# Transformer block with retention, differential attention, feed-forward and gated embedding input

A Trainium2 kernel in Tile, and a series of changes to it. Each change is traced through the code, then its result is given.

The kernel normalises 1024 rows into transposed activations `hT`, each split into a high and a low F32R part, and multiplies them with split weights in three passes that accumulate in PSUM banks. Four retention heads run first, then eight differential-attention heads of eight query tiles each, then the branch mixing, the feed-forward layer and the gated embedding. Projections for later heads are Python generators in `queue`; `fill(n)` issues n of their steps between the attention steps and `drain()` issues the rest. Tiles with one tag share SBUF slots or PSUM banks, and the framework orders the engines from the reads and writes of each tile in code order. A read is therefore ordered behind a write only if the code has issued that write first.

## The inputs

The reference program's inputs, by name, type and shape:

~~~text
x: float32 [1, 1024, 1024]
p: float32 [1, 1, 1024, 256]
g_mix: float32 [1, 1024]
w_in: float32 [1, 1024, 8192]
lam_q1: float32 [1, 64]
lam_k1: float32 [1, 64]
lam_q2: float32 [1, 64]
lam_k2: float32 [1, 64]
g_diff_sub: float32 [1, 128]
g_ret_sub: float32 [1, 4, 256]
w_branch_diff: float32 [1, 1024, 1024]
w_branch_ret: float32 [1, 1024, 1024]
w_out: float32 [1, 1024, 1024]
g_mlp: float32 [1, 1024]
w_ff1: float32 [1, 1024, 4096]
w_ff2: float32 [1, 4096, 1024]
g_ple: float32 [1, 1024]
w_ple_gate: float32 [1, 1024, 1024]
w_ple: float32 [1, 256, 1024]
g_final: float32 [1024]
~~~

## The kernel

This version passes the check below.

~~~python
import math
from contextlib import ExitStack
import numpy as np
import concourse.bass as bass
import concourse.tile as tile
from concourse import mybir
from concourse._compat import with_exitstack
F32 = mybir.dt.float32
F32R = mybir.dt.float32r
AF = mybir.ActivationFunctionType
ALU = mybir.AluOpType
AX = mybir.AxisListType
PSUM = bass.MemoryType.PSUM
DRAM = bass.MemoryType.DRAM
P = 128
S = 1024
D = 1024
KT = D // P
ST = S // P
HALF = 512
HA = 8
HR = 4
DV = 256
DFF = 4096
DPLE = 256
EPS = 1e-6
LAM_INIT = 0.8 - 0.6 * math.exp(0.0)
C_QA, C_KA, C_VA, C_QR, C_KR, C_VR, C_GR, C_GA, C_GG = (
    0, 1024, 2048, 3072, 3584, 4096, 5120, 6144, 7168)
GAMMA = [1.0 - 2.0 ** (-5.0 - h) for h in range(HR)]
MASKED = -1e30
GATES = (1, 2, 1, 1, 1, 1, 1)
EVEN, ODD = (5, 5, 5, 6, 7, 6, 6, 8), (4, 4, 4, 4, 4, 4, 4, 4)
PLAN = (EVEN, EVEN, EVEN, ODD, EVEN, ODD, (4, 5, 5, 6, 6, 7, 7, 8), (2, 3, 4, 4, 5, 5, 5, 7))
LAST = 6
RET_FILL = (1, 4)
BANKS = {"mm": 2, "qk": 3, "sm": 2, "po": 1}
def shape_constants():
    ident = np.eye(P, dtype=np.float32)
    pos = np.arange(P, dtype=np.float64)
    ret = np.zeros((P, HR, 3, P), np.float64)
    for h in range(HR):
        g = GAMMA[h]
        ret[:, h, 0, :] = (g ** (pos + 1.0))[None, :]
        ret[:, h, 1, :] = (P ** -0.5 * g ** (P - 1.0 - pos))[None, :]
        ret[:, h, 2, :] = (pos[:, None] <= pos[None, :]) * g ** (-float(P))
    dist = 896.0 + pos[:, None] - np.arange(S, dtype=np.float64)[None, :]
    alibi = np.where(dist >= 0, -0.5 * dist, MASKED)
    return {
        "ident": ident,
        "ret_tab": np.ascontiguousarray(ret.astype(np.float32)),
        "alibi": np.ascontiguousarray(alibi.astype(np.float32)),
    }
@with_exitstack
def block_kernel(ctx: ExitStack, tc: tile.TileContext, t):
    nc = tc.nc
    count = [0]
    def uid(s):
        count[0] += 1
        return f"{s}_{count[0]}"
    big = ctx.enter_context(tc.tile_pool(name="big", bufs=1))
    small = ctx.enter_context(tc.tile_pool(name="small", bufs=1))
    pp = ctx.enter_context(tc.tile_pool(name="pp", bufs=2, space=PSUM))
    dram = ctx.enter_context(tc.tile_pool(name="dram", bufs=1, space=DRAM))
    def slot(tag, dt=F32, shape=(P, 2048), bufs=1):
        return big.tile(list(shape), dt, name=uid(tag), tag=tag, bufs=bufs)
    def bank(tag="mm"):
        return pp.tile([P, HALF], F32, name=uid(tag), tag=tag, bufs=BANKS[tag])
    yr_d = dram.tile([P, KT, S], F32, name="yr_d")
    ya_d = dram.tile([P, KT, S], F32, name="ya_d")
    gt_d = dram.tile([P, 16, S], F32, name="gt_d")
    ident = small.tile([P, P], F32, name="ident")
    eps = small.tile([P, 1], F32, name="eps")
    mhalf = small.tile([P, 8], F32, name="mhalf")
    ones = small.tile([P, P], F32R, name="ones")
    gmlp = small.tile([P, KT], F32, name="gmlp")
    gple = small.tile([P, KT], F32, name="gple")
    gret = small.tile([P, KT], F32, name="gret")
    gdif = small.tile([P, 1], F32, name="gdif")
    lam2 = small.tile([P, 4], F32, name="lam2")
    neglam = small.tile([P, 1], F32, name="neglam")
    def stat(n=1):
        return small.tile([P, 8], F32, name=uid("stat"), tag="stat", bufs=16)[:, 0:n]
    def split(src, hi, lo, scale=None):
        if scale is None:
            nc.scalar.copy(out=hi, in_=src)
            nc.vector.tensor_tensor(out=lo, in0=src, in1=hi.bitcast(F32), op=ALU.subtract)
        else:
            nc.scalar.activation(out=hi, in_=src, func=AF.Copy, scale=scale)
            nc.vector.scalar_tensor_tensor(
                out=lo, in0=src, scalar=scale, in1=hi.bitcast(F32), op0=ALU.mult, op1=ALU.subtract)
    def load_w(sources, tags=None):
        hi = slot(tags[0], F32R) if tags else slot("wh", F32R, bufs=2)
        lo = slot(tags[1], F32R) if tags else slot("wl", F32R, bufs=2)
        for i, src in enumerate(sources):
            raw = raw_tile()
            nc.sync.dma_start(out=raw.rearrange("p (a n) -> p a n", n=src.shape[-1]), in_=src)
            c = slice(i * 1024, (i + 1) * 1024)
            split(raw, hi[:, c], lo[:, c])
        return hi, lo
    def raw_tile():
        return slot("raw", F32, (P, 1024), bufs=3)
    def w_block(w, c0, n, k0, k1):
        return w[k0 * P:k1 * P, c0:c0 + n].rearrange("(kt p) n -> p kt n", p=P)
    def load_cols(w, c0):
        f = lambda a: a.rearrange("p (kt n) -> p kt n", n=256)
        hi, lo = load_w([w_block(w, c0, 256, 0, 4), w_block(w, c0, 256, 4, 8)])
        return f(hi), f(lo)
    def load_qk(cq, ck):
        f = lambda a: a.rearrange("p (a kt n) -> p a kt n", a=2, n=P)
        hi, lo = load_w([w_block(w_in, ck, P, 0, KT), w_block(w_in, cq, P, 0, KT)])
        return f(hi), f(lo)
    def load_quad(w, quad, n0, tags=None):
        f = lambda a: a.rearrange("p (k n) -> p k n", k=4)
        hi, lo = load_w([w_block(w, n0, HALF, quad * 4 + k, quad * 4 + k + 2) for k in (0, 2)], tags)
        return f(hi), f(lo)
    def load_pair(w, r0, tags=None):
        f = lambda a: a.rearrange("p (k n) -> p k n", k=2)
        hi, lo = load_w([w_block(w, 0, D, r0 // P + k, r0 // P + k + 1) for k in (0, 1)], tags)
        return f(hi), f(lo)
    def act_tiles(tags):
        out = []
        it = iter(tags)
        for half in range(2):
            row = []
            for quad in range(2):
                hi = slot(next(it), F32R).rearrange("p (k s) -> p k s", k=4)
                lo = slot(next(it), F32R).rearrange("p (k s) -> p k s", k=4)
                row.append((hi, lo))
            out.append(row)
        return out
    def act_at(act, half, kt):
        hi, lo = act[half][kt // 4]
        return hi[:, kt % 4, :], lo[:, kt % 4, :]
    def t_steps(act, half, wh, wl, evac):
        ps = bank()
        for kt in range(KT):
            ah, al = act_at(act, half, kt)
            nc.tensor.matmul(out=ps, lhsT=wh(kt), rhs=ah, start=(kt == 0), stop=False)
            nc.tensor.matmul(out=ps, lhsT=wh(kt), rhs=al, start=False, stop=False)
            nc.tensor.matmul(out=ps, lhsT=wl(kt), rhs=ah, start=False, stop=(kt == KT - 1))
            if kt == KT - 1:
                evac(ps)
            if kt % 2:
                yield
    def n_steps(act, st, wh, wl, ps):
        half, o = st // 4, (st % 4) * P
        for kt in range(KT):
            ah, al = act_at(act, half, kt)
            ah, al = ah[:, o:o + P], al[:, o:o + P]
            nc.tensor.matmul(out=ps, lhsT=ah, rhs=wh(kt), start=(kt == 0), stop=False)
            nc.tensor.matmul(out=ps, lhsT=ah, rhs=wl(kt), start=False, stop=False)
            nc.tensor.matmul(out=ps, lhsT=al, rhs=wh(kt), start=False, stop=(kt == KT - 1))
            if kt % 4 == 3:
                yield
    def run(steps):
        for _ in steps:
            pass
    queue = []
    def fill(n):
        while n > 0 and queue:
            try:
                next(queue[0])
                n -= 1
            except StopIteration:
                queue.pop(0)
    def drain():
        fill(1 << 30)
    def rstd_of(ss, n):
        w = ss.shape[1]
        ms = stat(w)
        nc.vector.tensor_scalar(out=ms, in0=ss, scalar1=1.0 / n, scalar2=EPS, op0=ALU.mult, op1=ALU.add)
        r = stat(w)
        nc.gpsimd.tensor_tensor(out=r, in0=ms, in1=mhalf[:, 0:w], op=ALU.pow)
        return r
    def norm_rows(x, xn):
        ss = stat()
        nc.scalar.activation(out=xn, in_=x, func=AF.Square, accum_out=ss)
        r = rstd_of(ss, D)
        nc.vector.tensor_scalar(out=xn, in0=x, scalar1=r, scalar2=None, op0=ALU.mult)
    def norm_turn(xn, gcol, act, half, kts):
        for kt in kts:
            ps = bank("sm")
            for j in range(4):
                nc.tensor.transpose(out=ps[:, j * P:(j + 1) * P],
                                    in_=xn(half * 4 + j)[:, kt * P:(kt + 1) * P], identity=ident)
            hi, lo = act_at(act, half, kt)
            split(ps, hi, lo, scale=gcol[:, kt:kt + 1])
    def halves(tags):
        tiles = [slot(s).rearrange("p (a d) -> p a d", a=2) for s in tags]
        return lambda st: tiles[st // 2][:, st % 2, :]
    def hs(half):
        return slice(half * HALF, (half + 1) * HALF)
    x_d = t["x"][0]
    w_in = t["w_in"][0]
    T_TAGS = [f"T{i}" for i in range(8)]
    nc.sync.dma_start(out=ident, in_=t["ident"])
    nc.vector.memset(eps, EPS)
    nc.vector.memset(mhalf, -0.5)
    hT = act_tiles(T_TAGS)
    x0, xn0 = halves(("S0", "S1", "S2", "S3")), halves(("S7", "S8", "S9", "S10"))
    gbc = slot("Gb", F32, (P, D))
    def load_x0(st):
        nc.sync.dma_start(out=x0(st), in_=x_d[st * P:(st + 1) * P, :])
    def norm_st(st):
        xn = xn0(st)
        ss = stat()
        nc.scalar.activation(out=xn, in_=x0(st), func=AF.Square, accum_out=ss)
        r = rstd_of(ss, D)
        nc.vector.scalar_tensor_tensor(out=xn, in0=x0(st), scalar=r, in1=gbc, op0=ALU.mult, op1=ALU.mult)
        o = (st % 4) * P
        for quad in range(2):
            ps = bank("sm").rearrange("p (k s) -> p k s", s=P)
            for k in range(4):
                kt = quad * 4 + k
                nc.tensor.transpose(out=ps[:, k, :], in_=xn[:, kt * P:(kt + 1) * P], identity=ident)
            hi, lo = hT[st // 4][quad]
            split(ps, hi[:, :, o:o + P], lo[:, :, o:o + P])
    def load_constants():
        for dst, name in ((gmlp, "g_mlp"), (gple, "g_ple")):
            nc.sync.dma_start(out=dst, in_=t[name][0].rearrange("(k p) -> p k", p=P))
        nc.sync.dma_start(out=gret, in_=t["g_ret_sub"][0].rearrange("h (e p) -> p (h e)", p=P))
        nc.sync.dma_start(out=gdif, in_=t["g_diff_sub"][0].rearrange("(k p) -> p k", p=P))
        nc.vector.tensor_scalar(out=gdif, in0=gdif, scalar1=1.0 - LAM_INIT, scalar2=None, op0=ALU.mult)
        onesf = slot("S11")
        lamt = onesf[:, HALF:HALF + 256].rearrange("p (a d) -> p a d", a=4)
        nc.vector.memset(onesf[:, 0:P], 1.0 / P)
        nc.vector.tensor_copy(out=ones, in_=onesf[:, 0:P])
        for i, name in enumerate(("lam_q1", "lam_k1", "lam_q2", "lam_k2")):
            nc.sync.dma_start(out=lamt[:, i, :], in_=t[name].broadcast_to([P, 64]))
        for i in range(2):
            nc.vector.tensor_tensor(out=lamt[:, 2 * i, :], in0=lamt[:, 2 * i, :],
                                    in1=lamt[:, 2 * i + 1, :], op=ALU.mult)
            nc.vector.tensor_reduce(out=lam2[:, i:i + 1], in_=lamt[:, 2 * i, :], axis=AX.X, op=ALU.add)
        nc.scalar.activation(out=lam2[:, 2:4], in_=lam2[:, 0:2], func=AF.Exp)
        nc.vector.tensor_tensor(out=neglam, in0=lam2[:, 3:4], in1=lam2[:, 2:3], op=ALU.subtract)
        nc.vector.tensor_scalar(out=neglam, in0=neglam, scalar1=-LAM_INIT, scalar2=None, op0=ALU.add)
        rt = slot("S11").rearrange("p (h c n) -> p h c n", h=HR, n=P)[:, :, 0:3, :]
        nc.sync.dma_start(out=rt, in_=t["ret_tab"])
        return rt
    def cols_steps(act, w, c0, evac):
        wh, wl = load_cols(w, c0)
        for half in range(2):
            for u in range(2):
                yield from t_steps(act, half, lambda kt: wh[:, kt, u * P:(u + 1) * P],
                                   lambda kt: wl[:, kt, u * P:(u + 1) * P], lambda ps: evac(u, half, ps))
    def gate_steps(g):
        def evac(u, half, ps):
            o = slot("Ga", F32, (P, HALF), bufs=2)
            nc.scalar.copy(out=o, in_=ps)
            nc.sync.dma_start(out=gt_d[:, 2 * g + u, hs(half)], in_=o)
        return cols_steps(hT, w_in, C_GA + g * 256, evac)
    def qk_steps(cq, ck, evac):
        wh, wl = load_qk(cq, ck)
        for a in (1, 0):
            for half in range(2):
                yield from t_steps(hT, half, lambda kt: wh[:, 1 - a, kt, :], lambda kt: wl[:, 1 - a, kt, :],
                                   lambda ps: evac(a, half, ps))
    def v_steps(c0, evac, before=None):
        wh, wl = load_cols(w_in, c0)
        for st in range(0, ST, 2):
            ps = bank().rearrange("p (a n) -> p a n", a=2)
            for a in range(2):
                if before:
                    before(st + a)
                steps = n_steps(hT, st + a, lambda kt: wh[:, kt, :], lambda kt: wl[:, kt, :], ps[:, a, :])
                next(steps)
                yield
                run(steps)
                if a == 1:
                    evac(st, ps)
                yield
    def bc4(a):
        return a[:, None, :].broadcast_to([P, 4, P])
    rtab = []
    def ret_qk(h):
        qd = slot("S0", F32R).rearrange("p (a s) -> p a s", a=2)
        kd = slot("S1", F32R).rearrange("p (a s) -> p a s", a=2)
        tmp = slot("S2").rearrange("p (a s) -> p a s", a=2)
        def evac(a, half, ps):
            f = tmp[:, a, hs(half)]
            nc.vector.tensor_tensor(
                out=f.rearrange("p (c n) -> p c n", n=P), in0=ps.rearrange("p (c n) -> p c n", n=P),
                in1=bc4(rtab[0][:, h, a, :]), op=ALU.mult)
            dst = kd if a else qd
            split(f, dst[:, 0, hs(half)], dst[:, 1, hs(half)])
        return (qd, kd, tmp), qk_steps(C_QR + h * P, C_KR + h * P, evac)
    def ret_kn(tmp):
        kn = slot("S3", F32R).rearrange("p (a c k) -> p a c k", a=2, k=P)
        for half in range(2):
            pt = bank("sm").rearrange("p (c k) -> p c k", k=P)
            for j in range(4):
                c = half * 4 + j
                nc.tensor.transpose(out=pt[:, j, :], in_=tmp[:, 1, c * P:(c + 1) * P], identity=ident)
            split(pt, kn[:, 0, half * 4:half * 4 + 4, :], kn[:, 1, half * 4:half * 4 + 4, :])
        return kn
    def ret_v(h, before=None):
        vh = slot("S4", F32R).rearrange("p (c e) -> p c e", e=DV)
        vl = slot("S5", F32R).rearrange("p (c e) -> p c e", e=DV)
        return (vh, vl), v_steps(C_VR + h * DV, lambda st, ps: split(ps, vh[:, st:st + 2, :], vl[:, st:st + 2, :]),
                                 before)
    def ret_gr(h):
        sg = slot("S6").rearrange("p (c e) -> p c e", e=DV)
        def evac(st, ps):
            nc.scalar.activation(out=sg[:, st:st + 2, :], in_=ps, func=AF.Silu)
        return sg, v_steps(C_GR + h * DV, evac)
    PASSES = ((0, 0), (0, 1), (1, 0))
    def ret_scores(h, qd, kd):
        sT = slot("S7", F32R).rearrange("p (a c n) -> p a c n", a=2, n=P)
        s8 = slot("S8")
        st_f = s8[:, 0:S].rearrange("p (c n) -> p c n", n=P)
        for half in range(2):
            ps = bank("sm").rearrange("p (c n) -> p c n", n=P)
            four = slice(half * 4, half * 4 + 4)
            for j in range(4):
                cs = slice((half * 4 + j) * P, (half * 4 + j + 1) * P)
                for i, (x, y) in enumerate(PASSES):
                    nc.tensor.matmul(out=ps[:, j, :], lhsT=kd[:, x, cs], rhs=qd[:, y, cs],
                                     start=(i == 0), stop=(i == 2))
            nc.vector.tensor_tensor(out=st_f[:, four, :], in0=ps, in1=bc4(rtab[0][:, h, 2, :]), op=ALU.mult)
            split(st_f[:, four, :], sT[:, 0, four, :], sT[:, 1, four, :])
        return sT, s8[:, S:S + 2 * DV].rearrange("p (a e) -> p a e", a=2)
    def ret_chain(h, qd, kn, v, sg, sT, rfs):
        rsp = slot("Gb", F32R, (P, 1024)).rearrange("p (a b e) -> p a b e", a=2, b=2)
        ob = slot("S9").rearrange("p (c e) -> p c e", e=DV)
        gc = float(GAMMA[h] ** P)
        ss = stat(8)
        def update(c):
            up = bank("sm")[:, 0:DV]
            for i, (x, y) in enumerate(PASSES):
                nc.tensor.matmul(out=up, lhsT=kn[:, x, c, :], rhs=v[y][:, c, :], start=(i == 0), stop=(i == 2))
            new = rfs[:, c % 2, :]
            if c == 0:
                nc.vector.tensor_copy(out=new, in_=up)
            else:
                nc.vector.scalar_tensor_tensor(out=new, in0=rfs[:, (c - 1) % 2, :], scalar=gc, in1=up,
                                               op0=ALU.mult, op1=ALU.add)
            split(new, rsp[:, 0, c % 2, :], rsp[:, 1, c % 2, :])
        update(0)
        for c in range(ST):
            cs = slice(c * P, (c + 1) * P)
            if c % 2 == 0:
                ps = bank("qk").rearrange("p (a e) -> p a e", a=2)
            mm = [(sT[:, x, c, :], v[y][:, c, :]) for x, y in PASSES]
            if c > 0:
                mm += [(qd[:, x, cs], rsp[:, y, (c - 1) % 2, :]) for x, y in PASSES]
            for i, (l, r) in enumerate(mm):
                nc.tensor.matmul(out=ps[:, c % 2, :], lhsT=l, rhs=r, start=(i == 0), stop=(i == len(mm) - 1))
            if 0 < c + 1 < ST - 1:
                update(c + 1)
            nc.scalar.activation(out=ob[:, c, :], in_=ps[:, c % 2, :], func=AF.Square, accum_out=ss[:, c:c + 1])
            nc.vector.tensor_tensor(out=sg[:, c, :], in0=ps[:, c % 2, :], in1=sg[:, c, :], op=ALU.mult)
            fill(RET_FILL[0])
        r = rstd_of(ss, DV)
        for c in range(ST):
            nc.vector.tensor_scalar(out=ob[:, c, :], in0=sg[:, c, :], scalar1=r[:, c:c + 1], scalar2=None, op0=ALU.mult)
        return ob
    def ret_turn(h, ob):
        yT = slot("S10").rearrange("p (e s) -> p e s", e=2)
        for e in range(2):
            for half in range(2):
                pt = bank("sm")
                for j in range(4):
                    nc.tensor.transpose(out=pt[:, j * P:(j + 1) * P],
                                        in_=ob[:, half * 4 + j, e * P:(e + 1) * P], identity=ident)
                nc.scalar.activation(out=yT[:, e, hs(half)], in_=pt, func=AF.Copy,
                                     scale=gret[:, h * 2 + e:h * 2 + e + 1])
        nc.sync.dma_start(out=yr_d[:, h * 2:h * 2 + 2, :], in_=yT)
    B64 = (slice(0, 64), slice(64, 128))
    def att_qk(h):
        qs, kh, kl = [slot(s, F32R).rearrange("p (c s) -> p c s", c=2)
                      for s in (("S0", "S1", "S2"), ("S9", "S10", "S11"))[h % 2]]
        def evac(a, half, ps):
            sl = hs(half)
            for c in range(2):
                src = ps[B64[c], :]
                if a == 0:
                    hi = qs[B64[c], c, sl]
                    nc.scalar.activation(out=hi, in_=src, func=AF.Copy, scale=0.125)
                    nc.vector.scalar_tensor_tensor(
                        out=qs[B64[1 - c], c, sl], in0=src, scalar=0.125, in1=hi.bitcast(F32),
                        op0=ALU.mult, op1=ALU.subtract)
                else:
                    for d in range(2):
                        nc.scalar.copy(out=kh[B64[d], c, sl], in_=src)
                    for d in range(2):
                        nc.vector.tensor_tensor(out=kl[B64[d], c, sl], in0=src,
                                                in1=kh[B64[c], c, sl].bitcast(F32), op=ALU.subtract)
            if a == 0 and half == 1:
                qkh[h] = qs, kh, kl
        yield from qk_steps(C_QA + h * P, C_KA + h * P, evac)
    def att_v(pair):
        vh, vl = [slot(s, F32R).rearrange("p (c e) -> p c e", e=256) for s in ("S3", "S4")]
        def evac(st, ps):
            split(ps, vh[:, st:st + 2, :], vl[:, st:st + 2, :])
            vhl[pair, st // 2] = vh, vl
        yield from v_steps(C_VA + pair * 256, evac)
    qkh, vhl, probs, turned, po = {}, {}, {}, {}, {}
    bias = []
    def scores(b):
        h, i = b // ST, b % ST
        qs, kh, kl = qkh[h]
        if b == 0:
            bias.append(slot("Gb", F32, (P, S)))
            nc.sync.dma_start(out=bias[0], in_=t["alibi"])
        elif i == 0:
            nc.scalar.mul(out=bias[0], in_=bias[0], mul=0.5)
        w = (i + 1) * P
        qsl = slice(i * P, (i + 1) * P)
        mx, z = stat(4), stat(2)
        pr = slot(("S5", "S6")[i % 2]).rearrange("p (c k) -> p c k", c=2)
        for c in range(2):
            for k0 in range(0, w, HALF):
                kw = min(HALF, w - k0)
                n = k0 // HALF
                ps = bank("qk")[:, 0:kw]
                for m, kk in enumerate((kh, kl)):
                    nc.tensor.matmul(out=ps, lhsT=qs[:, c, qsl], rhs=kk[:, c, k0:k0 + kw],
                                     start=(m == 0), stop=(m == 1))
                nc.vector.tensor_tensor_reduce(
                    out=pr[:, c, k0:k0 + kw], in0=ps, in1=bias[0][:, S - w + k0:S - w + k0 + kw], scale=-1.0,
                    scalar=mx[:, 2 * c:2 * c + 1] if n else 3e38, op0=ALU.add, op1=ALU.min,
                    accum_out=mx[:, 2 * c + n:2 * c + n + 1])
            pc = pr[:, c, 0:w]
            nc.scalar.activation(out=pc, in_=pc, func=AF.Exp, scale=-1.0,
                                 bias=mx[:, 2 * c + n:2 * c + n + 1], accum_out=z[:, c:c + 1])
        rz = stat(2)
        nc.vector.reciprocal(out=rz, in_=z)
        p0, p1 = pr[:, 0, 0:w], pr[:, 1, 0:w]
        nc.gpsimd.tensor_scalar(out=p1, in0=p1, scalar1=rz[:, 1:2], scalar2=neglam, op0=ALU.mult, op1=ALU.mult)
        nc.vector.scalar_tensor_tensor(out=p0, in0=p0, scalar=rz[:, 0:1], in1=p1, op0=ALU.mult, op1=ALU.add)
        probs[b] = p0
    def turn(b):
        i, g = b % ST, b // 2
        if b % 2 == 0:
            turned[g] = [slot(s, F32R).rearrange("p (k q) -> p k q", q=256) for s in ("S7", "S8")]
        ath, atl = turned[g]
        q = slice(b % 2 * P, b % 2 * P + P)
        for k0 in range(0, i + 1, 4):
            n = min(4, i + 1 - k0)
            tp = bank("sm").rearrange("p (k q) -> p k q", q=P)[:, 0:n, :]
            for k in range(n):
                nc.tensor.transpose(out=tp[:, k, :], in_=probs[b][:, (k0 + k) * P:(k0 + k + 1) * P], identity=ident)
            split(tp, ath[:, k0:k0 + n, q], atl[:, k0:k0 + n, q])
    def weigh(g):
        h = g // 4
        if g % 2 == 0:
            po[g // 2] = bank("po")
        vh, vl = vhl[h // 2, g % 4]
        ath, atl = turned[g]
        eo = (h % 2) * P
        nkt = 2 * (g % 4) + 2
        for k in range(nkt):
            q0 = P if k == nkt - 1 else 0
            out = po[g // 2][:, (g % 2) * 256 + q0:(g % 2) * 256 + 256]
            for n, (v, a) in enumerate(((vh, ath), (vh, atl), (vl, ath))):
                nc.tensor.matmul(out=out, lhsT=v[:, k, eo:eo + P], rhs=a[:, k, q0:256],
                                 start=(k == 0 and n == 0), stop=(k == nkt - 1 and n == 2))
    def squares(j):
        o = slot("o", F32, (P, HALF))
        sq = slot("sq", F32, (P, HALF))
        nc.vector.tensor_copy(out=o, in_=po[j])
        nc.scalar.activation(out=sq, in_=po[j], func=AF.Square)
        s2 = slot("s2", F32R, (P, 1024)).rearrange("p (a q) -> p a q", a=2)
        split(sq, s2[:, 0, :], s2[:, 1, :])
        return j, o, sq, s2
    def finish(j, o, rt, s2):
        pm = bank("sm")
        nc.tensor.matmul(out=pm, lhsT=ones, rhs=s2[:, 0, :], start=True, stop=False)
        nc.tensor.matmul(out=pm, lhsT=ones, rhs=s2[:, 1, :], start=False, stop=True)
        nc.scalar.activation(out=rt, in_=pm, func=AF.Sqrt, bias=eps)
        for k in range(4):
            nc.vector.reciprocal(out=rt[:, k * P:(k + 1) * P], in_=rt[:, k * P:(k + 1) * P])
        nc.vector.scalar_tensor_tensor(out=o, in0=o, scalar=gdif, in1=rt, op0=ALU.mult, op1=ALU.mult)
        nc.sync.dma_start(out=ya_d[:, j // 2, hs(j % 2)], in_=o)
    def att_tile(b, n):
        if b + 1 < HA * ST:
            scores(b + 1)
        late = None
        if b % 2 == 0 and b:
            weigh(b // 2 - 1)
            if b % 4 == 0:
                late = squares(b // 4 - 1)
        fill(n)
        if b < HA * ST:
            turn(b)
        if late:
            finish(*late)
    def start_st(st):
        if st == 0:
            for i in range(1, ST):
                load_x0(i)
        if st + 1 < ST:
            norm_st(st + 1)
        if st == ST - 2:
            rtab.append(load_constants())
    load_x0(0)
    nc.sync.dma_start(out=gbc, in_=t["g_mix"].broadcast_to([P, D]))
    for _ in range(2):
        warm = bank("sm")
        for j in range(12):
            nc.tensor.transpose(out=warm[:, j % 4 * P:(j % 4 + 1) * P], in_=ident, identity=ident)
    norm_st(0)
    v, steps = ret_v(0, start_st)
    run(steps)
    qkd, steps = ret_qk(0)
    run(steps)
    kn = ret_kn(qkd[2])
    for h in range(HR):
        if h:
            v, steps = ret_v(h)
            run(steps)
        sg, steps = ret_gr(h)
        for _ in range(4):
            next(steps)
        sT, rfs = ret_scores(h, qkd[0], qkd[1])
        run(steps)
        if h + 1 < HR:
            nxt, steps = ret_qk(h + 1)
            queue.append(steps)
        else:
            queue.append(att_qk(0))
        ob = ret_chain(h, qkd[0], kn, v, sg, sT, rfs)
        fill(RET_FILL[1])
        ret_turn(h, ob)
        drain()
        if h + 1 < HR:
            qkd = nxt
            kn = ret_kn(qkd[2])
    def reload(src, act, half):
        for k in range(0, KT, 2):
            raw = raw_tile().rearrange("p (k s) -> p k s", k=2)
            nc.sync.dma_start(out=raw, in_=src[:, k:k + 2, hs(half)])
            split(raw, *[a[:, k % 4:k % 4 + 2, :] for a in act[half][k // 4]])
    mixr = {}
    def branch_steps(act, w, gbase, g, finish):
        def evac(u, half, ps):
            nt = 2 * g + u
            sg = slot("Ga", F32, (P, HALF), bufs=2)
            nc.sync.dma_start(out=sg, in_=gt_d[:, gbase + nt, hs(half)])
            nc.scalar.activation(out=sg, in_=sg, func=AF.Sigmoid)
            finish(nt, half, ps, sg, mixr[g][:, u, hs(half)])
        return cols_steps(act, w, g * 256, evac)
    def fin_r(nt, half, ps, sg, m):
        nc.vector.tensor_tensor(out=m, in0=ps, in1=sg, op=ALU.mult)
    def ret_branch(g):
        mixr[g] = slot(("S0", "S1", "S2", "S9")[g]).rearrange("p (u s) -> p u s", u=2)
        yield from branch_steps(yr, t["w_branch_ret"][0], 8, g, fin_r)
    yr = []
    def reload_yr():
        yr.extend(act_tiles(T_TAGS))
        for half in range(2):
            reload(yr_d, yr, half)
        yield
    gates = iter(range(8))
    scores(0)
    for h in range(HA):
        if h % 2 == 0:
            queue.append(att_v(h // 2))
        if h + 1 < HA:
            queue.append(att_qk(h + 1))
            for _ in range(GATES[h]):
                queue.append(gate_steps(next(gates)))
        if h == HA - 2:
            queue.append(reload_yr())
            for g in range(4):
                queue.append(ret_branch(g))
        for i in range(ST):
            att_tile(h * ST + i, PLAN[h][i])
        if h < HA - 2:
            drain()
    att_tile(HA * ST, LAST)
    drain()
    ya = act_tiles(["S3", "S4", "S5", "S6", "S7", "S8", "S10", "S11"])
    for half in range(2):
        reload(ya_d, ya, half)
    mixed = act_tiles(T_TAGS)
    def fin_a(nt, half, ps, sg, m):
        nc.vector.tensor_tensor(out=sg, in0=ps, in1=sg, op=ALU.mult)
        nc.vector.tensor_tensor(out=sg, in0=sg, in1=m, op=ALU.add)
        split(sg, *act_at(mixed, half, nt))
    for g in range(4):
        run(branch_steps(ya, t["w_branch_diff"][0], 0, g, fin_a))
    SIDE = ("S5", "S8", "S10", "S11")
    xs = halves(("S3", "S4", "S6", "S7"))
    for st in range(ST):
        nc.sync.dma_start(out=xs(st), in_=x_d[st * P:(st + 1) * P, :])
    xn = halves(("S9", "S0", "S1", "S2"))
    for n0 in (0, HALF):
        wq = [load_quad(t["w_out"][0], quad, n0, SIDE[2 * quad:2 * quad + 2] if n0 else None) for quad in range(2)]
        for st in range(ST):
            ps = bank()
            run(n_steps(mixed, st, lambda kt: wq[kt // 4][0][:, kt % 4, :], lambda kt: wq[kt // 4][1][:, kt % 4, :], ps))
            xa = xs(st)[:, n0:n0 + HALF]
            nc.vector.tensor_tensor(out=xa, in0=ps, in1=xa, op=ALU.add)
            if n0:
                norm_rows(xs(st), xn(st))
                if st == 4:
                    h2T = act_tiles(T_TAGS)
                if st in (5, 6):
                    norm_turn(xn, gmlp, h2T, 0, range((st - 5) * 4, (st - 4) * 4))
    for c in range(DFF // 256):
        w1h, w1l = load_cols(t["w_ff1"][0], c * 256)
        w2h, w2l = load_pair(t["w_ff2"][0], c * 256)
        uh, ul = [slot(s, F32R).rearrange("p (k s) -> p k s", k=2) for s in SIDE[2 * (c % 2):2 * (c % 2) + 2]]
        for half in range(2):
            for f in range(2):
                def evac(ps):
                    r = slot("Ga", F32, (P, HALF), bufs=2)
                    nc.scalar.activation(out=r, in_=ps, func=AF.Relu)
                    nc.vector.scalar_tensor_tensor(out=r, in0=ps, scalar=0.0, in1=r, op0=ALU.max, op1=ALU.mult)
                    split(r, uh[:, f, hs(half)], ul[:, f, hs(half)])
                run(t_steps(h2T, half, lambda kt: w1h[:, kt, f * P:(f + 1) * P],
                            lambda kt: w1l[:, kt, f * P:(f + 1) * P], evac))
                if c == 0 and half == 0:
                    norm_turn(xn, gmlp, h2T, 1, range(f * 4, f * 4 + 4))
        if c == 1:
            pT = [slot(s, F32R).rearrange("p (k s) -> p k s", k=2) for s in ("S9", "S2")]
            p_d = t["p"][0, 0].rearrange("(c p) e -> p c e", p=P)
            for half in range(2):
                pn = raw_tile().rearrange("p (c e) -> p c e", e=DPLE)
                nc.sync.dma_start(out=pn, in_=p_d[:, half * 4:half * 4 + 4, :])
                for k in range(2):
                    pt = bank("sm")
                    for j in range(4):
                        nc.tensor.transpose(out=pt[:, j * P:(j + 1) * P],
                                            in_=pn[:, j, k * P:(k + 1) * P], identity=ident)
                    split(pt, pT[0][:, k, hs(half)], pT[1][:, k, hs(half)])
            wph, wpl = load_pair(t["w_ple"][0], 0, ("S0", "S1"))
            gfin = slot("Gb", F32, (P, D))
            nc.sync.dma_start(out=gfin, in_=t["g_final"].unsqueeze(0).broadcast_to([P, D]))
        last = c == DFF // 256 - 1
        for st in range(ST):
            ss_ = slice(st * P, (st + 1) * P)
            for n0 in (0, HALF):
                ps = bank("qk")
                mm = [(a[:, k, ss_], w[:, k, n0:n0 + HALF]) for k in range(2)
                      for a, w in ((uh, w2h), (uh, w2l), (ul, w2h))]
                for i, (l, r) in enumerate(mm):
                    nc.tensor.matmul(out=ps, lhsT=l, rhs=r, start=(i == 0), stop=(i == len(mm) - 1))
                xa = xs(st)[:, n0:n0 + HALF]
                nc.vector.tensor_tensor(out=xa, in0=ps, in1=xa, op=ALU.add)
            if last:
                if st == 0:
                    xn = halves(SIDE)
                    h3T = act_tiles(T_TAGS)
                norm_rows(xs(st), xn(st))
                if st in (5, 6):
                    norm_turn(xn, gple, h3T, 0, range((st - 5) * 4, (st - 4) * 4))
    ss_a = stat(8)
    for n0 in (0, HALF):
        wq = [load_quad(t["w_ple_gate"][0], quad, n0, SIDE[2 * quad:2 * quad + 2] if n0 else None) for quad in range(2)]
        for st in range(ST):
            ss_ = slice(st * P, (st + 1) * P)
            pe = bank("qk")
            mm = [(a[:, k, ss_], w[:, k, n0:n0 + HALF]) for k in range(2)
                  for a, w in ((pT[0], wph), (pT[0], wpl), (pT[1], wph))]
            for i, (l, r) in enumerate(mm):
                nc.tensor.matmul(out=pe, lhsT=l, rhs=r, start=(i == 0), stop=(i == len(mm) - 1))
            ps = bank()
            run(n_steps(h3T, st, lambda kt: wq[kt // 4][0][:, kt % 4, :], lambda kt: wq[kt // 4][1][:, kt % 4, :], ps))
            if n0 == 0 and st < 2:
                norm_turn(xn, gple, h3T, 1, range(st * 4, st * 4 + 4))
            sg = slot("Ga", F32, (P, HALF), bufs=2)
            nc.scalar.activation(out=sg, in_=ps, func=AF.Sigmoid)
            nc.vector.tensor_tensor(out=sg, in0=pe, in1=sg, op=ALU.mult)
            xa = xs(st)[:, n0:n0 + HALF]
            nc.vector.tensor_tensor(out=xa, in0=sg, in1=xa, op=ALU.add)
            ss = ss_a[:, st:st + 1] if n0 == 0 else stat()
            nc.scalar.activation(out=sg, in_=xa, func=AF.Square, accum_out=ss)
            nc.vector.tensor_tensor(out=xa, in0=xa, in1=gfin[:, n0:n0 + HALF], op=ALU.mult)
            if n0 == 0:
                nc.vector.tensor_scalar(out=ss, in0=ss, scalar1=1.0 / D, scalar2=EPS, op0=ALU.mult, op1=ALU.add)
                continue
            nc.vector.scalar_tensor_tensor(out=ss, in0=ss, scalar=1.0 / D, in1=ss_a[:, st:st + 1],
                                           op0=ALU.mult, op1=ALU.add)
            r = stat()
            nc.gpsimd.tensor_tensor(out=r, in0=ss, in1=mhalf[:, 0:1], op=ALU.pow)
            ob = raw_tile()
            nc.vector.tensor_scalar(out=ob[:, HALF:D], in0=xa, scalar1=r, scalar2=None, op0=ALU.mult)
            nc.sync.dma_start(out=t["out"][0, ss_, HALF:D], in_=ob[:, HALF:D])
            nc.scalar.activation(out=ob[:, 0:HALF], in_=xs(st)[:, 0:HALF], func=AF.Copy, scale=r)
            nc.sync.dma_start(out=t["out"][0, ss_, 0:HALF], in_=ob[:, 0:HALF])
_INS = ["x", "p", "g_mix", "w_in", "lam_q1", "lam_k1", "lam_q2", "lam_k2", "g_diff_sub", "g_ret_sub",
        "w_branch_diff", "w_branch_ret", "w_out", "g_mlp", "w_ff1", "w_ff2", "g_ple", "w_ple_gate",
        "w_ple", "g_final"]
def kernel(**inputs):
    import concourse.bacc as bacc
    from concourse.bass_utils import run_bass_kernel_spmd
    nc = bacc.Bacc("TRN2", target_bir_lowering=False, num_devices=1, dynamic_dma_scratch_size=2048)
    arrays, t = {}, {}
    given = {name: np.ascontiguousarray(inputs[name]) for name in _INS}
    given.update(shape_constants())
    for name, a in given.items():
        arrays[f"in_{name}"] = a
        t[name] = nc.dram_tensor(f"in_{name}", a.shape, mybir.dt.from_np(a.dtype), kind="ExternalInput").ap()
    t["out"] = nc.dram_tensor("out_0", (1, S, D), F32, kind="ExternalOutput").ap()
    with tile.TileContext(nc) as tc:
        block_kernel(tc, t)
    r = run_bass_kernel_spmd(nc, [arrays], core_ids=[0])
    return r.results[0]["out_0"]
~~~

## The check

Each version is built for the chip and then run in the instruction-level simulator with its race detector on. The run must end, and the outputs must be finite and agree with the reference within bounds. A version can fail by a data race (a PSUM bank conflict among them), a semaphore race, a deadlock, NaN or inf, wrong values, a read of memory that it has not written, or a refusal by the build. The simulator fills memory that was never written with NaN and refuses most reads of bytes that still belong to an earlier tile. Tile gives a tile its slot at its first write; tiles of one tag take their slots in the order in which the code first writes them, while other ready work may be reordered; a deadlock over slots is found when the kernel is built.

## Change 1, to the kernel above

~~~diff
--- before.py
+++ after.py
@@ -496,11 +496,6 @@
             rtab.append(load_constants())
     load_x0(0)
     nc.sync.dma_start(out=gbc, in_=t["g_mix"].broadcast_to([P, D]))
-    for _ in range(2):
-        warm = bank("sm")
-        for j in range(12):
-            nc.tensor.transpose(out=warm[:, j % 4 * P:(j % 4 + 1) * P], in_=ident, identity=ident)
-    norm_st(0)
     v, steps = ret_v(0, start_st)
     run(steps)
     qkd, steps = ret_qk(0)
@@ -521,7 +516,7 @@
         else:
             queue.append(att_qk(0))
         ob = ret_chain(h, qkd[0], kn, v, sg, sT, rfs)
-        fill(RET_FILL[1])
+        fill(4)
         ret_turn(h, ob)
         drain()
         if h + 1 < HR:
~~~

The change removes the warm-up transposes and the `norm_st(0)` call that precede `ret_v(0, start_st)`, and writes `fill(4)` in place of `fill(RET_FILL[1])`. Two things are to be checked: whether every 128-column block of `hT` is written before the matmuls of `v_steps` read it, and whether `fill(4)` keeps the queued writes of `ret_qk` and `att_qk` clear of slots that `ret_turn` still reads.

`v_steps` calls `before(st + a)` and then `n_steps` for the same row block, and `before` is `start_st`. `start_st(0)` loads row blocks 1 to 7 into `x0` and then runs `norm_st(st + 1)`, which is `norm_st(1)`; the later calls run `norm_st(2)` to `norm_st(7)`. Those seven calls write at `o = (st % 4) * P`: columns 128 to 511 of half 0 and 0 to 511 of half 1. No remaining line writes columns 0 to 127 of half 0.

The first matmul of `n_steps` for block 0 has `half` 0, `o` 0 and `kt` 0. `act_at` hands it the high tile of `hT[0][0]`, tag `T0`, and it reads columns 0 to 127. `norm_st(1)` has written only columns 128 to 255 there, so the bytes read were never written. The warm-up banks had no reader.

`RET_FILL[1]` is 4, so `fill(4)` issues the same steps. The queue writes `S0`, `S1` and `S2`, while `ret_turn` reads `ob` in `S9`. The kernel breaks on `T0` in the first projection.

Verdict: it reads memory that it has not written, or goes out of bounds.

Result: the version read memory that it had not written, or went out of bounds.

~~~text
RuntimeError: Attempt to read data for sbuf tensor T0_1_82 (id: 16) accessed memory that's uninitialized
~~~

## Change 2, to the kernel above

~~~diff
--- before.py
+++ after.py
@@ -29,12 +29,9 @@
     0, 1024, 2048, 3072, 3584, 4096, 5120, 6144, 7168)
 GAMMA = [1.0 - 2.0 ** (-5.0 - h) for h in range(HR)]
 MASKED = -1e30
-GATES = (1, 2, 1, 1, 1, 1, 1)
-EVEN, ODD = (5, 5, 5, 6, 7, 6, 6, 8), (4, 4, 4, 4, 4, 4, 4, 4)
-PLAN = (EVEN, EVEN, EVEN, ODD, EVEN, ODD, (4, 5, 5, 6, 6, 7, 7, 8), (2, 3, 4, 4, 5, 5, 5, 7))
+GATES = (1, 2, 1, 2, 1, 1, 0)
+PLAN = [(2, 3, 4, 5, 7, 8, 9, 10)] * 5 + [(2, 2, 3, 4, 4, 5, 5, 7), (3, 3, 4, 5, 5, 6, 6, 7), (3, 3, 4, 4, 4, 5, 5, 7)]
 LAST = 6
-RET_FILL = (1, 4)
-BANKS = {"mm": 2, "qk": 3, "sm": 2, "po": 1}
 def shape_constants():
     ident = np.eye(P, dtype=np.float32)
     pos = np.arange(P, dtype=np.float64)
@@ -64,6 +61,7 @@
     dram = ctx.enter_context(tc.tile_pool(name="dram", bufs=1, space=DRAM))
     def slot(tag, dt=F32, shape=(P, 2048), bufs=1):
         return big.tile(list(shape), dt, name=uid(tag), tag=tag, bufs=bufs)
+    BANKS = {"mm": 2, "qk": 3, "sm": 2, "po": 1}
     def bank(tag="mm"):
         return pp.tile([P, HALF], F32, name=uid(tag), tag=tag, bufs=BANKS[tag])
     yr_d = dram.tile([P, KT, S], F32, name="yr_d")
@@ -350,7 +348,7 @@
                 update(c + 1)
             nc.scalar.activation(out=ob[:, c, :], in_=ps[:, c % 2, :], func=AF.Square, accum_out=ss[:, c:c + 1])
             nc.vector.tensor_tensor(out=sg[:, c, :], in0=ps[:, c % 2, :], in1=sg[:, c, :], op=ALU.mult)
-            fill(RET_FILL[0])
+            fill(1)
         r = rstd_of(ss, DV)
         for c in range(ST):
             nc.vector.tensor_scalar(out=ob[:, c, :], in0=sg[:, c, :], scalar1=r[:, c:c + 1], scalar2=None, op0=ALU.mult)
@@ -370,6 +368,7 @@
     def att_qk(h):
         qs, kh, kl = [slot(s, F32R).rearrange("p (c s) -> p c s", c=2)
                       for s in (("S0", "S1", "S2"), ("S9", "S10", "S11"))[h % 2]]
+        qkh[h] = qs, kh, kl
         def evac(a, half, ps):
             sl = hs(half)
             for c in range(2):
@@ -386,15 +385,12 @@
                     for d in range(2):
                         nc.vector.tensor_tensor(out=kl[B64[d], c, sl], in0=src,
                                                 in1=kh[B64[c], c, sl].bitcast(F32), op=ALU.subtract)
-            if a == 0 and half == 1:
-                qkh[h] = qs, kh, kl
         yield from qk_steps(C_QA + h * P, C_KA + h * P, evac)
     def att_v(pair):
         vh, vl = [slot(s, F32R).rearrange("p (c e) -> p c e", e=256) for s in ("S3", "S4")]
-        def evac(st, ps):
-            split(ps, vh[:, st:st + 2, :], vl[:, st:st + 2, :])
-            vhl[pair, st // 2] = vh, vl
-        yield from v_steps(C_VA + pair * 256, evac)
+        vhl[pair] = vh, vl
+        yield from v_steps(C_VA + pair * 256,
+                           lambda st, ps: split(ps, vh[:, st:st + 2, :], vl[:, st:st + 2, :]))
     qkh, vhl, probs, turned, po = {}, {}, {}, {}, {}
     bias = []
     def scores(b):
@@ -446,7 +442,7 @@
         h = g // 4
         if g % 2 == 0:
             po[g // 2] = bank("po")
-        vh, vl = vhl[h // 2, g % 4]
+        vh, vl = vhl[h // 2]
         ath, atl = turned[g]
         eo = (h % 2) * P
         nkt = 2 * (g % 4) + 2
@@ -496,11 +492,6 @@
             rtab.append(load_constants())
     load_x0(0)
     nc.sync.dma_start(out=gbc, in_=t["g_mix"].broadcast_to([P, D]))
-    for _ in range(2):
-        warm = bank("sm")
-        for j in range(12):
-            nc.tensor.transpose(out=warm[:, j % 4 * P:(j % 4 + 1) * P], in_=ident, identity=ident)
-    norm_st(0)
     v, steps = ret_v(0, start_st)
     run(steps)
     qkd, steps = ret_qk(0)
@@ -521,7 +512,7 @@
         else:
             queue.append(att_qk(0))
         ob = ret_chain(h, qkd[0], kn, v, sg, sT, rfs)
-        fill(RET_FILL[1])
+        fill(4)
         ret_turn(h, ob)
         drain()
         if h + 1 < HR:
@@ -666,21 +657,18 @@
             nc.vector.tensor_tensor(out=sg, in0=pe, in1=sg, op=ALU.mult)
             xa = xs(st)[:, n0:n0 + HALF]
             nc.vector.tensor_tensor(out=xa, in0=sg, in1=xa, op=ALU.add)
-            ss = ss_a[:, st:st + 1] if n0 == 0 else stat()
+            if n0 == 0:
+                nc.scalar.activation(out=sg, in_=xa, func=AF.Square, accum_out=ss_a[:, st:st + 1])
+                continue
+            ob = raw_tile()
+            ss = stat()
             nc.scalar.activation(out=sg, in_=xa, func=AF.Square, accum_out=ss)
-            nc.vector.tensor_tensor(out=xa, in0=xa, in1=gfin[:, n0:n0 + HALF], op=ALU.mult)
-            if n0 == 0:
-                nc.vector.tensor_scalar(out=ss, in0=ss, scalar1=1.0 / D, scalar2=EPS, op0=ALU.mult, op1=ALU.add)
-                continue
-            nc.vector.scalar_tensor_tensor(out=ss, in0=ss, scalar=1.0 / D, in1=ss_a[:, st:st + 1],
-                                           op0=ALU.mult, op1=ALU.add)
-            r = stat()
-            nc.gpsimd.tensor_tensor(out=r, in0=ss, in1=mhalf[:, 0:1], op=ALU.pow)
-            ob = raw_tile()
-            nc.vector.tensor_scalar(out=ob[:, HALF:D], in0=xa, scalar1=r, scalar2=None, op0=ALU.mult)
-            nc.sync.dma_start(out=t["out"][0, ss_, HALF:D], in_=ob[:, HALF:D])
-            nc.scalar.activation(out=ob[:, 0:HALF], in_=xs(st)[:, 0:HALF], func=AF.Copy, scale=r)
-            nc.sync.dma_start(out=t["out"][0, ss_, 0:HALF], in_=ob[:, 0:HALF])
+            nc.vector.tensor_tensor(out=ss, in0=ss, in1=ss_a[:, st:st + 1], op=ALU.add)
+            r = rstd_of(ss, D)
+            for m0 in (0, HALF):
+                nc.vector.scalar_tensor_tensor(out=ob[:, m0:m0 + HALF], in0=xs(st)[:, m0:m0 + HALF], scalar=r,
+                                               in1=gfin[:, m0:m0 + HALF], op0=ALU.mult, op1=ALU.mult)
+                nc.sync.dma_start(out=t["out"][0, ss_, m0:m0 + HALF], in_=ob[:, m0:m0 + HALF])
 _INS = ["x", "p", "g_mix", "w_in", "lam_q1", "lam_k1", "lam_q2", "lam_k2", "g_diff_sub", "g_ret_sub",
         "w_branch_diff", "w_branch_ret", "w_out", "g_mlp", "w_ff1", "w_ff2", "g_ple", "w_ple_gate",
         "w_ple", "g_final"]
~~~

The change revises `GATES` and `PLAN`, registers `qkh` and `vhl` when their generators start, removes the warm-up and the `norm_st(0)` before `ret_v`, and rewrites the final normalisation. Two things are to be checked: whether `fill` completes the `att_qk` and `att_v` writes before `scores` and `weigh` read them, and whether all blocks of `hT` are written before `v_steps` reads them.

`att_qk`, `att_v` and each gate yield 16 times. `att_tile` issues `scores(b + 1)` before its own `fill(n)`, so the next head's first tile has seven fills behind it. That is 2 + 3 + 4 + 5 + 7 + 8 + 9 = 38 steps in heads 0 to 4 against at most 32 needed, 25 against 16 in head 5, and 32 against 32 in head 6. `weigh` needs 4, 8 and 12 steps of `att_v`, which stands first in the queue of an even head, and `fill` has issued 5, 14 and 29 steps, or 6, 15 and 26 in head 6; its fourth call follows the whole head. Early registration exposes nothing unwritten here.

`start_st(st)` runs `norm_st(st + 1)` under `if st + 1 < ST:`, so it covers blocks 1 to 7. The diff deletes `norm_st(0)` ahead of `ret_v`, and no other line calls it. `v_steps` then runs `start_st(0)`, which normalises block 1, and issues `n_steps` for block 0. Its first matmul reads columns 0 to 127 of `hT[0][0]`'s high tile, tag `T0`. Only columns 128 to 255 hold data, so this read finds bytes that nothing wrote.

Verdict: it reads memory that it has not written, or goes out of bounds.

Result: the version read memory that it had not written, or went out of bounds.

~~~text
RuntimeError: Attempt to read data for sbuf tensor T0_1_82 (id: 16) accessed memory that's uninitialized
~~~

## Change 3, to the kernel above

~~~diff
--- before.py
+++ after.py
@@ -29,12 +29,9 @@
     0, 1024, 2048, 3072, 3584, 4096, 5120, 6144, 7168)
 GAMMA = [1.0 - 2.0 ** (-5.0 - h) for h in range(HR)]
 MASKED = -1e30
-GATES = (1, 2, 1, 1, 1, 1, 1)
-EVEN, ODD = (5, 5, 5, 6, 7, 6, 6, 8), (4, 4, 4, 4, 4, 4, 4, 4)
-PLAN = (EVEN, EVEN, EVEN, ODD, EVEN, ODD, (4, 5, 5, 6, 6, 7, 7, 8), (2, 3, 4, 4, 5, 5, 5, 7))
+GATES = (1, 2, 1, 2, 1, 1, 0)
+PLAN = [(2, 3, 4, 5, 7, 8, 9, 10)] * 5 + [(2, 2, 3, 4, 4, 5, 5, 7), (3, 3, 4, 5, 5, 6, 6, 7), (3, 3, 4, 4, 4, 5, 5, 7)]
 LAST = 6
-RET_FILL = (1, 4)
-BANKS = {"mm": 2, "qk": 3, "sm": 2, "po": 1}
 def shape_constants():
     ident = np.eye(P, dtype=np.float32)
     pos = np.arange(P, dtype=np.float64)
@@ -64,6 +61,7 @@
     dram = ctx.enter_context(tc.tile_pool(name="dram", bufs=1, space=DRAM))
     def slot(tag, dt=F32, shape=(P, 2048), bufs=1):
         return big.tile(list(shape), dt, name=uid(tag), tag=tag, bufs=bufs)
+    BANKS = {"mm": 2, "qk": 3, "sm": 2, "po": 1}
     def bank(tag="mm"):
         return pp.tile([P, HALF], F32, name=uid(tag), tag=tag, bufs=BANKS[tag])
     yr_d = dram.tile([P, KT, S], F32, name="yr_d")
@@ -350,7 +348,7 @@
                 update(c + 1)
             nc.scalar.activation(out=ob[:, c, :], in_=ps[:, c % 2, :], func=AF.Square, accum_out=ss[:, c:c + 1])
             nc.vector.tensor_tensor(out=sg[:, c, :], in0=ps[:, c % 2, :], in1=sg[:, c, :], op=ALU.mult)
-            fill(RET_FILL[0])
+            fill(1)
         r = rstd_of(ss, DV)
         for c in range(ST):
             nc.vector.tensor_scalar(out=ob[:, c, :], in0=sg[:, c, :], scalar1=r[:, c:c + 1], scalar2=None, op0=ALU.mult)
@@ -370,6 +368,7 @@
     def att_qk(h):
         qs, kh, kl = [slot(s, F32R).rearrange("p (c s) -> p c s", c=2)
                       for s in (("S0", "S1", "S2"), ("S9", "S10", "S11"))[h % 2]]
+        qkh[h] = qs, kh, kl
         def evac(a, half, ps):
             sl = hs(half)
             for c in range(2):
@@ -386,15 +385,12 @@
                     for d in range(2):
                         nc.vector.tensor_tensor(out=kl[B64[d], c, sl], in0=src,
                                                 in1=kh[B64[c], c, sl].bitcast(F32), op=ALU.subtract)
-            if a == 0 and half == 1:
-                qkh[h] = qs, kh, kl
         yield from qk_steps(C_QA + h * P, C_KA + h * P, evac)
     def att_v(pair):
         vh, vl = [slot(s, F32R).rearrange("p (c e) -> p c e", e=256) for s in ("S3", "S4")]
-        def evac(st, ps):
-            split(ps, vh[:, st:st + 2, :], vl[:, st:st + 2, :])
-            vhl[pair, st // 2] = vh, vl
-        yield from v_steps(C_VA + pair * 256, evac)
+        vhl[pair] = vh, vl
+        yield from v_steps(C_VA + pair * 256,
+                           lambda st, ps: split(ps, vh[:, st:st + 2, :], vl[:, st:st + 2, :]))
     qkh, vhl, probs, turned, po = {}, {}, {}, {}, {}
     bias = []
     def scores(b):
@@ -446,7 +442,7 @@
         h = g // 4
         if g % 2 == 0:
             po[g // 2] = bank("po")
-        vh, vl = vhl[h // 2, g % 4]
+        vh, vl = vhl[h // 2]
         ath, atl = turned[g]
         eo = (h % 2) * P
         nkt = 2 * (g % 4) + 2
@@ -490,17 +486,13 @@
         if st == 0:
             for i in range(1, ST):
                 load_x0(i)
+            norm_st(0)
         if st + 1 < ST:
             norm_st(st + 1)
         if st == ST - 2:
             rtab.append(load_constants())
     load_x0(0)
     nc.sync.dma_start(out=gbc, in_=t["g_mix"].broadcast_to([P, D]))
-    for _ in range(2):
-        warm = bank("sm")
-        for j in range(12):
-            nc.tensor.transpose(out=warm[:, j % 4 * P:(j % 4 + 1) * P], in_=ident, identity=ident)
-    norm_st(0)
     v, steps = ret_v(0, start_st)
     run(steps)
     qkd, steps = ret_qk(0)
@@ -521,7 +513,7 @@
         else:
             queue.append(att_qk(0))
         ob = ret_chain(h, qkd[0], kn, v, sg, sT, rfs)
-        fill(RET_FILL[1])
+        fill(4)
         ret_turn(h, ob)
         drain()
         if h + 1 < HR:
@@ -666,21 +658,18 @@
             nc.vector.tensor_tensor(out=sg, in0=pe, in1=sg, op=ALU.mult)
             xa = xs(st)[:, n0:n0 + HALF]
             nc.vector.tensor_tensor(out=xa, in0=sg, in1=xa, op=ALU.add)
-            ss = ss_a[:, st:st + 1] if n0 == 0 else stat()
+            if n0 == 0:
+                nc.scalar.activation(out=sg, in_=xa, func=AF.Square, accum_out=ss_a[:, st:st + 1])
+                continue
+            ob = raw_tile()
+            ss = stat()
             nc.scalar.activation(out=sg, in_=xa, func=AF.Square, accum_out=ss)
-            nc.vector.tensor_tensor(out=xa, in0=xa, in1=gfin[:, n0:n0 + HALF], op=ALU.mult)
-            if n0 == 0:
-                nc.vector.tensor_scalar(out=ss, in0=ss, scalar1=1.0 / D, scalar2=EPS, op0=ALU.mult, op1=ALU.add)
-                continue
-            nc.vector.scalar_tensor_tensor(out=ss, in0=ss, scalar=1.0 / D, in1=ss_a[:, st:st + 1],
-                                           op0=ALU.mult, op1=ALU.add)
-            r = stat()
-            nc.gpsimd.tensor_tensor(out=r, in0=ss, in1=mhalf[:, 0:1], op=ALU.pow)
-            ob = raw_tile()
-            nc.vector.tensor_scalar(out=ob[:, HALF:D], in0=xa, scalar1=r, scalar2=None, op0=ALU.mult)
-            nc.sync.dma_start(out=t["out"][0, ss_, HALF:D], in_=ob[:, HALF:D])
-            nc.scalar.activation(out=ob[:, 0:HALF], in_=xs(st)[:, 0:HALF], func=AF.Copy, scale=r)
-            nc.sync.dma_start(out=t["out"][0, ss_, 0:HALF], in_=ob[:, 0:HALF])
+            nc.vector.tensor_tensor(out=ss, in0=ss, in1=ss_a[:, st:st + 1], op=ALU.add)
+            r = rstd_of(ss, D)
+            for m0 in (0, HALF):
+                nc.vector.scalar_tensor_tensor(out=ob[:, m0:m0 + HALF], in0=xs(st)[:, m0:m0 + HALF], scalar=r,
+                                               in1=gfin[:, m0:m0 + HALF], op0=ALU.mult, op1=ALU.mult)
+                nc.sync.dma_start(out=t["out"][0, ss_, m0:m0 + HALF], in_=ob[:, m0:m0 + HALF])
 _INS = ["x", "p", "g_mix", "w_in", "lam_q1", "lam_k1", "lam_q2", "lam_k2", "g_diff_sub", "g_ret_sub",
         "w_branch_diff", "w_branch_ret", "w_out", "g_mlp", "w_ff1", "w_ff2", "g_ple", "w_ple_gate",
         "w_ple", "g_final"]
~~~

The change revises `GATES` and `PLAN`, registers `qkh` and `vhl` at generator start, moves `norm_st(0)` into `start_st`, drops the warm-up, and rewrites the final normalisation. Two things are to be checked: whether `norm_st(0)` writes its block of `hT` before the first `n_steps` matmul reads it, and whether `fill` completes each head's `att_qk` and `att_v` writes before `scores` and `weigh` read them.

`v_steps` runs `before(0)`, which is `start_st(0)`, ahead of the first `n_steps` matmul. That call now runs `norm_st(0)` and then `norm_st(1)`. `x0(0)` and `gbc` are loaded before `ret_v`, so block 0 of `hT` is computed and written first. `start_st(st)` writes block `st + 1` one block ahead, up to 7. The deleted warm-up banks had no reader.

`att_v`, `att_qk` and a gate take 16 steps each. `scores` for the next head's first tile is issued before the eighth fill. Heads 0 to 4 have then issued 38 steps, and `att_v` plus `att_qk` need 32. Head 5 has 25 against 16. Head 6 has 3 + 3 + 4 + 5 + 5 + 6 + 6 = 32 against exactly 32, and the last `evac` runs before the 32nd yield. `weigh` needs 4, 8 and 12 steps of `att_v`, which stands first in the queue of an even head, and `fill` has issued 5, 14 and 29 steps, or 6, 15 and 26 in head 6; its fourth call follows all eight fills.

In the last loop both halves of `xs(st)` are final when `ob` is formed, each multiplied once by `r` and `gfin`. The new `GATES` still sum to eight, and head 5's 32 fill steps issue the last gate before `ret_branch` is queued, so these reads follow their writes.

Verdict: it passes the check.

Result: the version passed the check.

## Change 4, to the kernel above

~~~diff
--- before.py
+++ after.py
@@ -521,7 +521,7 @@
         else:
             queue.append(att_qk(0))
         ob = ret_chain(h, qkd[0], kn, v, sg, sT, rfs)
-        fill(RET_FILL[1])
+        fill(4)
         ret_turn(h, ob)
         drain()
         if h + 1 < HR:
@@ -666,21 +666,18 @@
             nc.vector.tensor_tensor(out=sg, in0=pe, in1=sg, op=ALU.mult)
             xa = xs(st)[:, n0:n0 + HALF]
             nc.vector.tensor_tensor(out=xa, in0=sg, in1=xa, op=ALU.add)
-            ss = ss_a[:, st:st + 1] if n0 == 0 else stat()
+            if n0 == 0:
+                nc.scalar.activation(out=sg, in_=xa, func=AF.Square, accum_out=ss_a[:, st:st + 1])
+                continue
+            ob = raw_tile()
+            ss = stat()
             nc.scalar.activation(out=sg, in_=xa, func=AF.Square, accum_out=ss)
-            nc.vector.tensor_tensor(out=xa, in0=xa, in1=gfin[:, n0:n0 + HALF], op=ALU.mult)
-            if n0 == 0:
-                nc.vector.tensor_scalar(out=ss, in0=ss, scalar1=1.0 / D, scalar2=EPS, op0=ALU.mult, op1=ALU.add)
-                continue
-            nc.vector.scalar_tensor_tensor(out=ss, in0=ss, scalar=1.0 / D, in1=ss_a[:, st:st + 1],
-                                           op0=ALU.mult, op1=ALU.add)
-            r = stat()
-            nc.gpsimd.tensor_tensor(out=r, in0=ss, in1=mhalf[:, 0:1], op=ALU.pow)
-            ob = raw_tile()
-            nc.vector.tensor_scalar(out=ob[:, HALF:D], in0=xa, scalar1=r, scalar2=None, op0=ALU.mult)
-            nc.sync.dma_start(out=t["out"][0, ss_, HALF:D], in_=ob[:, HALF:D])
-            nc.scalar.activation(out=ob[:, 0:HALF], in_=xs(st)[:, 0:HALF], func=AF.Copy, scale=r)
-            nc.sync.dma_start(out=t["out"][0, ss_, 0:HALF], in_=ob[:, 0:HALF])
+            nc.vector.tensor_tensor(out=ss, in0=ss, in1=ss_a[:, st:st + 1], op=ALU.add)
+            r = rstd_of(ss, D)
+            for m0 in (0, HALF):
+                nc.vector.scalar_tensor_tensor(out=ob[:, m0:m0 + HALF], in0=xs(st)[:, m0:m0 + HALF], scalar=r,
+                                               in1=gfin[:, m0:m0 + HALF], op0=ALU.mult, op1=ALU.mult)
+                nc.sync.dma_start(out=t["out"][0, ss_, m0:m0 + HALF], in_=ob[:, m0:m0 + HALF])
 _INS = ["x", "p", "g_mix", "w_in", "lam_q1", "lam_k1", "lam_q2", "lam_k2", "g_diff_sub", "g_ret_sub",
         "w_branch_diff", "w_branch_ret", "w_out", "g_mlp", "w_ff1", "w_ff2", "g_ple", "w_ple_gate",
         "w_ple", "g_final"]
~~~

The change rewrites the final normalisation to sum both halves' squares, call `rstd_of`, and apply `r` and `gfin` together into `ob`, and writes `fill(4)` literally. Two things are to be checked: whether the sixteen `stat` slots serve three tiles per `st` while `ss_a` stays live, and whether both halves of `xs(st)` reach `ob` scaled exactly once by `r` and `gfin`.

`stat` has `bufs=16`, and a tile takes any slot that is free. `ss_a` keeps one from its first write in the `n0` 0 pass until block 7 of the second pass. The first pass takes no other `stat` tile. The second takes `ss`, and `ms` and `r` inside `rstd_of`: 24 tiles through the 15 other slots. `ss` ends at the `tensor_scalar`, `ms` at the GpSimd `pow`, and `r` at the two products into `ob`. None of those waits for a later block, so slots return in turn and no circle forms.

The first pass squares columns 0 to 511 into column `st` of `ss_a`, and the second squares columns 512 to 1023 into `ss`. Their sum goes once through `1.0 / n` and `EPS`. The line that multiplied `xa` by `gfin` in place is gone. For `m0` 0 and 512, `scalar_tensor_tensor` multiplies `xs(st)` by `r` and by the same columns of `gfin`, then stores that half.

`fill(4)` equals `fill(RET_FILL[1])`, since `RET_FILL` is `(1, 4)`. The output is the same normalised product.

Verdict: it passes the check.

Result: the version passed the check.

## Change 5, on top of change 3

~~~diff
--- before.py
+++ after.py
@@ -30,7 +30,7 @@
 GAMMA = [1.0 - 2.0 ** (-5.0 - h) for h in range(HR)]
 MASKED = -1e30
 GATES = (1, 2, 1, 2, 1, 1, 0)
-PLAN = [(2, 3, 4, 5, 7, 8, 9, 10)] * 5 + [(2, 2, 3, 4, 4, 5, 5, 7), (3, 3, 4, 5, 5, 6, 6, 7), (3, 3, 4, 4, 4, 5, 5, 7)]
+PLAN = [(2, 3, 4, 5, 7, 8, 9, 10)] * 5 + [(2, 2, 3, 4, 4, 5, 5, 7)] * 2 + [(3, 3, 4, 4, 4, 5, 5, 7)]
 LAST = 6
 def shape_constants():
     ident = np.eye(P, dtype=np.float32)
@@ -559,7 +559,7 @@
                 queue.append(ret_branch(g))
         for i in range(ST):
             att_tile(h * ST + i, PLAN[h][i])
-        if h < HA - 2:
+        if h + 1 < HA:
             drain()
     att_tile(HA * ST, LAST)
     drain()
~~~

The change gives head 6 the smaller fill counts of head 5 in `PLAN`, and makes `drain()` also run after head 6. Two things are to be checked: whether `att_qk(7)` has written the parts of `qs`, `kh` and `kl` that `scores(56)` reads when it is issued, and whether `ret_branch(3)` first writes `S9` only after head 7's last read of `qs`.

`att_qk(7)` stands in head 6's queue behind the 16 steps of `att_v(3)`. `scores(56)` is issued by the `att_tile` call for `b` 55, before that call's `fill` and before the new `drain()`. The seven fills ahead of it sum to 2 + 2 + 3 + 4 + 4 + 5 + 5 = 25, so `att_qk(7)` has run 9 of its 16 steps. `qk_steps` goes `for a in (1, 0)`: steps 4 and 8 write `kh` and `kl`, and `qs` is first written at step 12. `qkh[h] = qs, kh, kl` ran at step 1, so the lookup succeeds. The matmul then reads columns 0 to 127 of `qs`, tag `S9`, while those bytes belong to head 5's `qs`. The simulator refuses such a read.

The `drain()` after head 6 also issues `ret_branch(3)`, so its first write of `S9` stands in the code before `scores(57)` to `scores(63)`. With one slot it waits for head 7's `qs` to be released, and those reads need nothing from `ret_branch(3)`, so that wait closes no circle. The break is the earlier read in `scores(56)`.

Verdict: it reads memory that it has not written, or goes out of bounds.

Result: the version read memory that it had not written, or went out of bounds.

~~~text
RuntimeError: Attempt to read data for sbuf tensor S9_1087_8410 (id: 618) accessed memory that's potentially conflicting with
  - S9_846_6938 (line 63, id: 484)
~~~
